# A change to a kernel

A Trainium2 kernel in Tile. Each change is traced through the code before it is run; then its result is given, and at the end why.

## The inputs

From the reference program:

~~~python
D_MODEL = 1024
BATCH = 1
SEQ = 256
DEPTH = 2
D_FF = 2816
CONV_K = 4
SSM_EXPAND = 2
SSM_INNER = SSM_EXPAND * D_MODEL
SSM_HEAD_DIM = 64
SSM_HEADS = SSM_INNER // SSM_HEAD_DIM
SSM_GROUPS = 4
SSM_STATE = 128
SSM_CONV_DIM = SSM_INNER + 2 * SSM_GROUPS * SSM_STATE
SSM_CHUNK = 128
DN_HEADS = 8
DN_HEAD_K = 128
DN_HEAD_V = 128
DN_K_DIM = DN_HEADS * DN_HEAD_K
DN_V_DIM = DN_HEADS * DN_HEAD_V
DN_CONV_DIM = 2 * DN_K_DIM + DN_V_DIM
DN_CHUNK = 64
IN_SPLIT_SIZES = (SSM_INNER, SSM_CONV_DIM, SSM_HEADS,
                  DN_CONV_DIM, DN_V_DIM, DN_HEADS, DN_HEADS,
                  D_MODEL, D_MODEL)
IN_DIM = sum(IN_SPLIT_SIZES)
EPS = 1e-6
kernel_name = "hybrid_ssd_gdn_macaron_trunk"
_drawn_inputs = setup_inputs
def setup_inputs(seed: int = 0) -> dict:
    key = jax.random.key(seed)
    k = jax.random.split(key, 23)
    f32 = jnp.float32
    def dense(kk, shape, fan_in):
        return jax.random.normal(kk, shape, f32) * fan_in ** -0.5
    def gain(kk, shape):
        return 1.0 + 0.02 * jax.random.normal(kk, shape, f32)
    def dt_bias(kk, shape):
        u = jax.random.uniform(kk, shape, f32)
        dt = jnp.exp(u * (math.log(0.1) - math.log(1e-3)) + math.log(1e-3))
        return dt + jnp.log(-jnp.expm1(-dt))
    def a_log(kk, shape):
        return jnp.log(jax.random.uniform(kk, shape, f32, 1.0, 16.0))
    L = DEPTH
    return {
        "x": jax.random.normal(k[0], (BATCH, SEQ, D_MODEL), f32),
        "ffn1_norm": gain(k[1], (L, D_MODEL)),
        "ffn1_w_in": dense(k[2], (L, D_MODEL, 2 * D_FF), D_MODEL),
        "ffn1_w_out": dense(k[3], (L, D_FF, D_MODEL), D_FF),
        "mix_norm": gain(k[4], (L, D_MODEL)),
        "w_in": dense(k[5], (L, D_MODEL, IN_DIM), D_MODEL),
        "ssm_conv_w": dense(k[6], (L, CONV_K, SSM_CONV_DIM), CONV_K),
        "ssm_conv_b": 0.02 * jax.random.normal(k[7], (L, SSM_CONV_DIM), f32),
        "ssm_dt_bias": dt_bias(k[8], (L, SSM_HEADS)),
        "ssm_a_log": a_log(k[9], (L, SSM_HEADS)),
        "ssm_d": 1.0 + 0.1 * jax.random.normal(k[10], (L, SSM_HEADS), f32),
        "ssm_norm": gain(k[11], (L, SSM_INNER)),
        "ssm_w_branch": dense(k[12], (L, SSM_INNER, D_MODEL), SSM_INNER),
        "dn_conv_w": dense(k[13], (L, CONV_K, DN_CONV_DIM), CONV_K),
        "dn_dt_bias": dt_bias(k[14], (L, DN_HEADS)),
        "dn_a_log": a_log(k[15], (L, DN_HEADS)),
        "dn_norm": gain(k[16], (L, DN_HEAD_V)),
        "dn_w_branch": dense(k[17], (L, DN_V_DIM, D_MODEL), DN_V_DIM),
        "w_out": dense(k[18], (L, D_MODEL, D_MODEL), D_MODEL),
        "ffn2_norm": gain(k[19], (L, D_MODEL)),
        "ffn2_w_in": dense(k[20], (L, D_MODEL, 2 * D_FF), D_MODEL),
        "ffn2_w_out": dense(k[21], (L, D_FF, D_MODEL), D_FF),
        "final_norm": gain(k[22], (D_MODEL,)),
    }
def setup_inputs(seed=0):
    import zlib
    import numpy as np
    out = dict(_drawn_inputs(seed))
    spreads = {}
    factors = {'ffn1_norm': 3.879,
     'ssm_conv_b': 2.948,
     'ssm_norm': 17.561,
     'dn_norm': 29.208,
     'ffn2_norm': 5.748,
     'final_norm': 7.957}
    for name, (base, spread) in spreads.items():
        noise = np.random.default_rng([zlib.crc32(name.encode()), seed]).standard_normal(out[name].shape)
        drawn = base * np.exp(spread * noise) if base else spread * noise
        out[name] = __import__('jax').numpy.asarray(drawn.astype(out[name].dtype))
    for name, factor in factors.items():
        out[name] = (out[name] * factor).astype(out[name].dtype)
    return out
~~~

## The kernel

This version passes the check below. Parts that the changes do not touch are left out, as marked.

~~~python
from contextlib import ExitStack, nullcontext
import concourse.bass as bass
import concourse.tile as tile
from concourse import mybir
from concourse._compat import with_exitstack
F32 = mybir.dt.float32
F32R = mybir.dt.float32r
I32 = mybir.dt.int32
AF = mybir.ActivationFunctionType
ALU = mybir.AluOpType
AX = mybir.AxisListType
PSUM = bass.MemoryType.PSUM
DRAM = bass.MemoryType.DRAM
P = 128
D = 1024
S = 256
DEPTH = 2
FF = 2816
EPS = 1e-6
KT = D // P
FC = FF // 256
GS = 4
LPW = 48 * 5 + 16 + 1
RPW = 112
CW = 7 * P
PRI = 400
NRAW = 5
NSPL = 5
PAIRS = tuple(range(FF // 256 - 1))
REST = tuple(p for p in range(FF // 256) if p not in PAIRS)
N_SUMS = 3 * len(PAIRS)
N_LATE = 3
EARLY = {4: 0, 8: 2, 12: 3, 16: 4}
AFTER = [1 + e * (2 * FC - 3) // (N_SUMS - N_LATE) for e in range(N_SUMS - N_LATE)] + [2 * (FC - 1)] * N_LATE
ORDER = """
z20 s z10 z11 s z21 s M k1 k0 q1 k2 k3 K10 q3 q0 K32 I v0 q2 I Q30 z30 v1 z31 v2 v3 V01 d0 d2 V23
I I d1 I I Q12 R b3/R b2/R b0/R R b1 R x00 R d3/R x01/R R P R R g10 g11 D0 E0 S0 x10 T0 D1 E1
x11 g12 o g13 S1 x20 T1 x21 N D2 E2 y S2 D3 E3 x30 x31 T2 g00 g01 g02 S3 g03 T3
""".split()
@with_exitstack
def trunk_kernel(ctx, tc, x, wst, wsm, norms, lpar, rpar, cst, out):
    nc = tc.nc
    V, A, G, PE = nc.vector, nc.scalar, nc.gpsimd, nc.tensor
    cpool = ctx.enter_context(tc.tile_pool(name="cpool", bufs=1))
    wpool = ctx.enter_context(tc.tile_pool(name="wpool", bufs=1))
    slots = ctx.enter_context(tc.tile_pool(name="slots", bufs=1))
    padp = ctx.enter_context(tc.tile_pool(name="padp", bufs=1))
    s2 = ctx.enter_context(tc.tile_pool(name="s2", bufs=9))
    sm = ctx.enter_context(tc.tile_pool(name="sm", bufs=1))
    padp.tile([P, 8], F32, name="pad")
    accp = ctx.enter_context(tc.tile_pool(name="accp", bufs=4, space=PSUM))
    trp = ctx.enter_context(tc.tile_pool(name="trp", bufs=2, space=PSUM))
    dram = ctx.enter_context(tc.tile_pool(name="dram", bufs=2, space=DRAM))
    def act(o, i, func=AF.Copy, **kw):
        return A.activation(out=o, in_=i, func=func, **kw)
    def tt(o, a, b, op):
        return V.tensor_tensor(out=o, in0=a, in1=b, op=op)
    def stt(o, a, s, b, op0, op1):
        return V.scalar_tensor_tensor(out=o, in0=a, scalar=s, in1=b, op0=op0, op1=op1)
    def ts(o, a, s1, op0, sc2=None, op1=None):
        if op1 is None:
            return V.tensor_scalar(out=o, in0=a, scalar1=s1, scalar2=None, op0=op0)
        return V.tensor_scalar(out=o, in0=a, scalar1=s1, scalar2=sc2, op0=op0, op1=op1)
    def f(ap):
        return ap.bitcast(F32)
    def tmp2(name):
        return s2.tile([P, 512], F32, tag="s2", name=name)
    turn = [0]
    def trb(name, side=None):
        if side is None:
            side = turn[0] % 2
            turn[0] += 1
        return trp.tile([P, 512], F32, tag=("tr", "tq")[side], name=name)
    def accb(name):
        return accp.tile([P, 512], F32, tag="acc", name=name)
    def small(shape, name, bufs=2):
        return sm.tile(shape, F32, tag=name, name=name, bufs=bufs)
    n_ffn = 2 + 2 * (FC - 1) + FC
    n_mix = (wst.shape[0] - 2 * DEPTH * n_ffn) // DEPTH
    def lower(w0, n):
        return (f"lower{n}", [w0 + q for q in PAIRS[2 * n : 2 * n + 2]])
# ... lines 82 to 95 left out
    for _ in range(DEPTH):
# ... lines 97 to 101 left out
        unit += n_ffn
    state = {"loaded": 0, "prepped": 0, "taken": 0, "last": None, "late": None, "hold": False, "bind": None, "middle": None, "pairs": 0}
    raws, halves, sums = {}, {}, {}
    def load(j):
# ... lines 106 to 108 left out
        if kind == "sums0":
            r = slots.tile([P, 4, 512], F32, tag=("sA", "sL")[state["pairs"] % 2], name="wpair")
            state["pairs"] += 1
            state["last"] = nc.sync.dma_start(r[:].rearrange("p b c -> p (b c)"), wst[u])
        else:
            r = wpool.tile([P, 1024], F32, tag="wraw", name="wraw", bufs=NRAW)
# ... lines 115 to 120 left out
    def prep(j):
        kind = stream[j][0]
        if kind in ("lower3", "lower4"):
            tags = ("y2", "y3") if kind == "lower3" else ("sI", "sG")
            hi, lo = (slots.tile([P, 1024], F32R, tag=t_, name="wlow") for t_ in tags)
        elif kind.startswith("lower"):
            both = slots.tile([P, 2, 1024], F32R, tag=("sJ", "sB", "sH")[int(kind[-1])], name="wlow")
            hi, lo = both[:, 0], both[:, 1]
        else:
            hi = wpool.tile([P, 1024], F32R, tag="whi", name="whi", bufs=NSPL)
            lo = wpool.tile([P, 1024], F32R, tag="wlo", name="wlo", bufs=NSPL)
        halves[j] = (hi, lo)
        if kind == "half" or kind.startswith("lower"):
            r = raws.pop(j)
            state["hi"] = act(hi[:], r[:])
            tt(lo[:], r[:], f(hi[:]), ALU.subtract)
            return
        h2, l2 = (w[:].rearrange("p (b c) -> p b c", b=2) for w in (hi, lo))
# ... lines 139 to 143 left out
        act(h2, src)
        tt(l2, src, f(h2), ALU.subtract)
        r, sm_ = sums["r"], sums["s"]
        if kind == "sums0":
            tt(sm_[:, 0], r[:, 1:2].to_broadcast([P, 2, 512]), src, ALU.subtract)
        elif kind == "sums1":
            tt(sm_[:, 1, 0], sm_[:, 0, 0], r[:, 3], ALU.subtract)
            tt(sm_[:, 1, 1], r[:, 2], sm_[:, 1, 0], ALU.add)
    def ahead(key, n, fn):
        while state[key] < min(n, len(stream)):
            with ExitStack() as order:
                if fn is prep:
                    for ins in state["bind"] or ():
                        order.enter_context(tc.issue_after(ins.ins))
                fn(state[key])
            state[key] += 1
    def take():
        j = state["taken"]
        state["taken"] = j + 1
        ahead("loaded", j + NSPL + NRAW - 1, load)
        ahead("prepped", j + 1 if state["hold"] else j + NSPL, prep)
        return halves.pop(j)
    def rsqrt(o, v, shape):
        state["pow"] = G.tensor_tensor(out=o, in0=v, in1=mhalf[:, 0:1].to_broadcast(shape), op=ALU.pow)
    def norm_vec(i):
        nw = cpool.tile([P, D], F32, tag="nw", name="nw")
        with tc.issue_after(state["last"].ins):
            nc.sync.dma_start(nw[:], norms[i].partition_broadcast(P))
        return [nw[:, n * 512 : (n + 1) * 512] for n in range(2)]
    h = cpool.tile([P, 2, D], F32, name="h")
    cs = cpool.tile([P, CW], F32, name="cs")
    row = slots.tile([1, D], F32, tag="y0", name="row")
# ... lines 176 to 184 left out
    U = cs[:, P : 2 * P]
    UU = cs[:, P : 3 * P]
    LIMN = cs[:, 3 * P : 3 * P + 64]
    LIMT = cs[:, 3 * P + 64 : 4 * P]
    SEL = [cs[:, 4 * P : 5 * P], cs[:, 5 * P : 6 * P]]
    LAST = cs[:, 6 * P : 7 * P]
    mhalf = cpool.tile([P, 1], F32, name="mhalf")
# ... lines 192 to 194 left out
    one = slots.tile([1, P], F32, tag="y1", name="one")
    V.memset(one[:], 1.0)
    def idle(n, behind=None):
        ps = trb("idle", 1)
        with tc.issue_after(behind.ins) if behind else nullcontext():
            PE.matmul(ps[:, :n], zero[:, 0:P], zero[:, :n], start=True, stop=True)
    idle(256)
    nw0 = [accb("nw0")[:] for _ in range(2)]
    for n in range(2):
        ins = PE.matmul(nw0[n], one[:], row[:, n * 512 : (n + 1) * 512], start=True, stop=True)
    idle(512, ins)
    uTh = cpool.tile([P, KT, S], F32R, name="uTh")
    uTl = cpool.tile([P, KT, S], F32R, name="uTl")
    def rstd_of(t):
        ss = small([P, 2], "ss")
        for n in (1, 0) if t else (0, 1):
            junk = tmp2("junk")
            state["sq"] = act(
                junk[:], h[:, t, n * 512 : (n + 1) * 512], AF.Square, scale=1.0 / 32.0, accum_out=ss[:, n : n + 1]
            )
        z = small([P, 2], "zz")
        ts(z[:, 0:1], ss[:, 0:1], ss[:, 1:2], ALU.add, EPS, ALU.add)
        rsqrt(z[:, 1:2], z[:, 0:1], [P, 1])
        return z[:, 1:2]
    def rms_chain(t, nw):
        r = rstd_of(t)
        hns = []
        for n in range(2):
            hn = tmp2("hn")
            ins = stt(hn[:], h[:, t, n * 512 : (n + 1) * 512], r, nw[n], ALU.mult, ALU.mult)
            hns.append(hn)
        return ins, hns
    def turn_in(t, hns, behind=None):
        for n in range(2):
            bank = trb("hnT", t)
            with tc.issue_after(behind.ins) if behind else nullcontext():
                for k in range(4):
                    ins = PE.transpose(bank[:, k * P : (k + 1) * P], hns[n][:, k * P : (k + 1) * P], ident)
            state["turned"] = ins
            oh = uTh[:, 4 * n : 4 * n + 4, t * P : (t + 1) * P]
            ol = uTl[:, 4 * n : 4 * n + 4, t * P : (t + 1) * P]
            bv = bank[:].rearrange("p (k t) -> p k t", k=4)
            done = [act(oh, bv), tt(ol, bv, f(oh), ALU.subtract)]
        return done
    def norm_in(nw, add, lead=2):
        for t in range(2):
            with tc.high_priority(offset=PRI):
                add(t)
                ins, hns = rms_chain(t, nw)
                if t == 1:
                    state["late"] = hns
                else:
                    square = state["sq"]
# ... lines 248 to 252 left out
    def first_norm(nw):
        with tc.high_priority(offset=PRI):
            done = turn_in(0, rms_chain(0, nw)[1])
            idle(512, state["turned"])
        with tc.issue_after(done[0].ins), tc.issue_after(done[1].ins):
            ahead("prepped", 1, prep)
        with tc.high_priority(offset=PRI), tc.issue_after(state["hi"].ins):
            ins, state["late"] = rms_chain(1, nw)
        with tc.issue_after(ins.ins):
            ahead("prepped", 2, prep)
    def mm3(ps, lh, ll, rh, rl, start, stop, shared=False):
        PE.matmul(ps, lh, rh, start=start, stop=False, skip_group_check=shared)
        PE.matmul(ps, lh, rl, start=False, stop=False, skip_group_check=shared)
        return PE.matmul(ps, ll, rh, start=False, stop=stop, skip_group_check=shared)
    def mm3w(ps, wh, wl, mh, ml, start, stop, shared=False):
        PE.matmul(ps, wh, mh, start=start, stop=False, skip_group_check=shared)
        PE.matmul(ps, wh, ml, start=False, stop=False, skip_group_check=shared)
        return PE.matmul(ps, wl, mh, start=False, stop=stop, skip_group_check=shared)
    def tok_half(ps, t, k0, w):
        wh, wl = w
        for kt in (k0, k0 + 1):
            cs_ = slice((kt - k0) * 512, (kt - k0 + 1) * 512)
            ts_ = slice(t * P, (t + 1) * P)
            ins = mm3(ps[t][:], uTh[:, kt, ts_], uTl[:, kt, ts_], wh[:, cs_], wl[:, cs_], kt == 0, kt == KT - 1)
        return ins
    def first_chunk(ps):
        state["hold"] = True
        ws = [take() for _ in range(3)]
        ins = tok_half(ps, 0, 0, ws[0])
        with tc.high_priority(offset=PRI):
            done = turn_in(1, state["late"], ins)
        state["late"] = None
        with tc.issue_after(done[0].ins):
            ws.append(take())
        state["hold"] = False
        ins = tok_half(ps, 0, 2, ws[1])
        with tc.issue_after(ins.ins):
            for t, q in ((0, 2), (1, 0), (1, 1), (1, 2), (0, 3), (1, 3)):
                tok_half(ps, t, 2 * q, ws[q])
    def tok_chunk(ps, ks):
        ws = [(k, take()) for k in ks[::2]]
        for t, (k0, w) in [(t, w) for t in range(2) for w in ws]:
            ins = tok_half(ps, t, k0, w)
            if state["late"] and k0 == 4:
                with tc.high_priority(offset=PRI):
                    turn_in(1, state.pop("late"), ins)
                state["late"] = None
        state["unit"] = ins
    def behind_unit():
        return tc.issue_after(state["unit"].ins)
    def chan_chunk(ps, between=None):
        ws = [take(), take()]
# ... lines 305 to 343 left out
    def adder(po):
        def add(t):
            for n in (1, 0) if t else (0, 1):
                hv = h[:, t, n * 512 : (n + 1) * 512]
                stt(hv, po[t][n][:], 0.5, hv, ALU.mult, ALU.add)
        return add
    def close(po, stat, n_k, nw):
        out_chunks(po, stat, list(range(2)), n_k - 1, group=2)
        out_chunks(po, stat, list(range(2, n_k - NSPL)), n_k - 1)
        state["hold"] = True
        out_chunks(po, stat, list(range(n_k - NSPL, n_k)), n_k - 1, group=NSPL)
        norm_in(nw, adder(po))
    def ffn(nxt):
        n_p, n_r = len(PAIRS), len(REST)
        sums["s"] = slots.tile([P, 2, 2, 512], F32, tag="sB", name="sums")
        kept = [slots.tile([P, 2 * n_r + n_p // 2, S], F32R, tag=t_, name="gh") for t_ in ("sE", "sF")]
# ... lines 360 to 362 left out
        def split(k, bv):
            act(gh[:, k : k + 2], bv)
            tt(gl[:, k : k + 2], bv, f(gh[:, k : k + 2]), ALU.subtract)
        blk = {}
        def blocks(p):
            blk[p] = slots.tile([P, 7, P], F32, tag=("y0", "y1")[PAIRS.index(p) % 2], name="blk")
            return blk[p][:, 0:2], blk[p][:, 4::2]
        def block_sums(p):
            x, i = blk.pop(p), PAIRS.index(p)
            tt(x[:, 2], x[:, 0], x[:, 4], ALU.add)
            tt(x[:, 0:4:3], x[:, 0:2], x[:, 1:3], ALU.subtract)
            tt(x[:, 5], x[:, 6], x[:, 3], ALU.add)
            ab[i] = slots.tile([P, 2, 7, P], F32R, tag=("sC", "sD")[i % 2], name="ab")
            hi, lo = ab[i][:, 0], ab[i][:, 1]
            act(hi, x[:])
            tt(lo, x[:], f(hi), ALU.subtract)
            for a_, v in zip(a12, (hi, lo)):
                act(a_[:, i], f(v[:, 6]))
# ... lines 381 to 385 left out
        gt = []
        with tc.high_priority(offset=PRI):
            for t in range(2):
                sg = tmp2("sg")
# ... lines 390 to 392 left out
        def first_pair(behind):
            bank = trb("gT", 1)
            with tc.high_priority(offset=PRI):
                with tc.issue_after(behind.ins):
                    for k in range(2):
                        for t in range(2):
                            PE.transpose(
                                bank[:, k * S + t * P : k * S + (t + 1) * P], gt[t][:, k * P : (k + 1) * P], ident
                            )
                for k, d in enumerate(blocks(0)):
                    act(d, bank[:, k * S : (k + 1) * S].rearrange("p (t i) -> p t i", t=2))
                block_sums(0)
# ... lines 405 to 419 left out
        for c in range(FC - 1):
# ... lines 421 to 425 left out
            for a in range(2):
                pc = trb("fc", 0)
                chan_chunk(pc, first_pair if c == a == 0 else None)
                sg = s2.tile([P, S], F32, tag="ca", name="sg", bufs=2)
# ... lines 430 to 449 left out
        def hv(t, n):
            return h[:, t, n * 512 : (n + 1) * 512]
        b7, b6 = extra
        with tc.high_priority(offset=PRI):
            u = tmp2("u2")
            act(u[:], po[1][0][:])
# ... lines 456 to 459 left out
            for o, v in ((hv(0, 0), w), (hv(0, 1), w), (hv(1, 1), u)):
                state["bind"] = [stt(o, v[:], 0.5, o, ALU.mult, ALU.add)]
        def stat(k, t):
            return gh[:, k, t * P : (t + 1) * P], gl[:, k, t * P : (t + 1) * P]
# ... lines 464 to 495 left out
    def mixer(l, nxt):
        with tc.issue_after(state["last"].ins):
            lp = cpool.tile([P, LPW], F32, tag="lp", name="lp")
            nc.sync.dma_start(lp[:], lpar[l])
            rp = cpool.tile([P, RPW], F32, tag="rp", name="rp")
            nc.sync.dma_start(rp[:], rpar[l].partition_broadcast(P))
            wsr = s2.tile([P, KT, 48], F32, tag="s2", name="wsr")
            nc.sync.dma_start(wsr[:], wsm[l])
        wsc = cpool.tile([P, KT, 2, 48], F32R, tag="wsc", name="wsc")
        act(wsc[:, :, 0], wsr[:])
        tt(wsc[:, :, 1], wsr[:], f(wsc[:, :, 0]), ALU.subtract)
        snw = lp[:, 240:256]
        dnw = lp[:, 256:257]
# ... lines 509 to 512 left out
        def tok_unit(key, part, done):
            if part != 1:
                open_[key] = [accb("t0"), accb("t1")]
            tok_chunk(open_[key], range(KT) if part is None else range(4 * part, 4 * part + 4))
            if part != 0:
                for t in range(2):
                    done(t, open_[key][t])
        def z_unit(g, part):
            if part != 1:
                yz[g] = slots.tile([P, 2, 512], F32, tag=f"y{g}", name="yz")
            tok_unit(("z", g), part, lambda t, ps: act(yz[g][:, t, :], ps[:], AF.Silu))
        def conv(ps, ti, dest, bias):
            cp = lp[:, 5 * ti : 5 * ti + 5]
            ca = s2.tile([P, S], F32, tag="ca", name="ca", bufs=2)
            if bias:
                act(ca[:], ps, AF.Identity, scale=cp[:, 3:4], bias=cp[:, 4:5])
            else:
                act(ca[:], ps, AF.Copy, scale=cp[:, 3:4])
            for j in range(1, 4):
                stt(ca[:, j:], ps[:, : S - j], cp[:, 3 - j : 4 - j], ca[:, j:], ALU.mult, ALU.add)
            act(dest, ca[:].rearrange("p (c i) -> p c i", c=4), AF.Silu)
        z_unit(0, None)
# ... lines 535 to 539 left out
        rows = sm.tile([40, 2, P], F32, tag="rows", name="rows", bufs=1)
        rdram = dram.tile([40, S], F32, tag="rdram", name="rdram")
        gbt = []
        def scalars():
# ... lines 544 to 548 left out
            smT = s2.tile([96, S], F32, tag="s2", name="smT")
# ... lines 550 to 554 left out
            ps_ = s2.tile([P, 2, 48], F32, tag="s2", name="ps_")
# ... lines 556 to 558 left out
            scr = s2.tile([P, 5, 2, 40], F32, tag="s2", name="scr")
            xb, ax, z, s_, q_ = (scr[:, i] for i in range(5))
            tt(xb, pv[:, :, 0:40], rp[:, None, 0:40].to_broadcast([P, 2, 40]), ALU.add)
            act(dq[:, :, 8:16], pv[:, :, 40:48], AF.Tanh, scale=0.5)
            ts(dq[:, :, 8:16], dq[:, :, 8:16], 0.5, ALU.mult, 0.5, ALU.add)
            ea = small([P, 40], "ea", 1)
            act(ea[:], alog, AF.Exp)
            stt(ax, xb, -1.0, xb, ALU.mult, ALU.max)
            act(z, ax, AF.Exp, scale=-1.0)
            ts(s_, z, 2.0, ALU.add)
            V.reciprocal(out=s_, in_=s_)
            tt(s_, s_, z, ALU.mult)
            tt(q_, s_, s_, ALU.mult)
            ts(z, q_, 1.0 / 15.0, ALU.mult)
            for d_ in (13.0, 11.0, 9.0, 7.0, 5.0, 3.0):
                stt(z, z, 1.0 / d_, q_, ALU.add, ALU.mult)
            stt(z, z, 1.0, s_, ALU.add, ALU.mult)
            ts(ax, xb, 0.0, ALU.max)
            stt(sp[:], z, 2.0, ax, ALU.mult, ALU.add)
            stt(la[:], sp[:], -1.0, ea[:, None, :].to_broadcast([P, 2, 40]), ALU.mult, ALU.mult)
            yield
            psr = trb("psr")
# ... lines 581 to 602 left out
        kP = slots.tile([P, 4, 4, 2, 64], F32, tag="sA", name="kP")
        qP = slots.tile([P, 4, 4, 2, 64], F32, tag="sB", name="qP")
        Q = slots.tile([P, 16, P], F32, tag="sC", name="Q")
        AT = slots.tile([P, 16, P], F32, tag="sD", name="AT")
        T = slots.tile([P, 16, P], F32, tag="sE", name="T")
        TT = slots.tile([P, 16, P], F32, tag="sF", name="TT")
        with tc.issue_after(state["pow"].ins):
            for z in (Q, AT, T, TT):
                G.memset(z[:], 0.0)
        dT = slots.tile([P, 16, 64], F32, tag="sI", name="dT")
        dN = slots.tile([P, 16, 64], F32, tag="y3", name="dN")
        kd = slots.tile([P, 3, 4, P], F32, tag="sG", name="kd")
        vb = slots.tile([P, 4, 4, P], F32, tag="sH", name="vb")
# ... lines 616 to 623 left out
        def masks():
            for hp in range(4):
                gb = s2.tile([P, 2, 4, 64], F32, tag="s2", name="gb")
# ... lines 627 to 631 left out
            for hp in range(4):
                hc = slice(4 * hp, 4 * hp + 4)
                for a in range(2):
                    rows_ = slice(64 * a, 64 * a + 64)
                    tt(
                        dT[rows_, hc], gbt[hp][rows_, a],
                        Gp[rows_, hp, :, None].to_broadcast([64, 4, 64]), ALU.subtract,
                    )
                    V.tensor_copy(egl[:, 2 * hp + a, :], gbt[hp][:, a, :, 63])
            for p0 in (0, 8):
                pr = slice(p0, p0 + 8)
                tt(dN[:, pr], dT[:, pr], LIMN[:, None, :].to_broadcast([P, 8, 64]), ALU.max)
                tt(dT[:, pr], dT[:, pr], LIMT[:, None, :].to_broadcast([P, 8, 64]), ALU.min)
                act(dN[:, pr], dN[:, pr], AF.Exp, scale=-1.0)
                act(dT[:, pr], dT[:, pr], AF.Exp)
            act(egl[:], egl[:], AF.Exp)
            lb = trb("lb")
            PE.matmul(lb[:, 0:32], LAST, ac[:, 0, 0:32], start=True, stop=True)
            tt(dE[:], lb[:, 0:32], ac[:, 0, 0:32], ALU.subtract)
            act(dE[:], dE[:], AF.Exp)
            act(eA[:], ac[:, 1, 0:32], AF.Exp)
            act(eG[:], Gp, AF.Exp)
        def turned(src, hp):
            bank = trb("turned")
            for c in range(4):
                PE.transpose(bank[:, c * P : (c + 1) * P], src[:, hp, c].rearrange("p a i -> p (a i)"), ident)
            nb = small([P, 4], "nb")
            junk = tmp2("x2")
            for c in range(4):
                sl = slice(c * P, (c + 1) * P)
                act(junk[:, sl], bank[:, sl], AF.Square, accum_out=nb[:, c : c + 1])
            return bank, nb
        def own(bank, x, y, hp):
            for c in range(4):
                for a in range(2):
                    PE.matmul(
                        bank[64 * a : 64 * a + 64, c * 64 : (c + 1) * 64], x[:, hp, c, a, :], y[:, hp, c, a, :],
                        start=True, stop=True,
                    )
        qev = {}
        def k_unit(hp):
# ... lines 673 to 676 left out
            def rest():
                ktb, nb = turned(kP, hp)
                yield
                ts(kq[:, hp], nb[:], EPS, ALU.add)
                c1 = small([P, 4], "c1")
                V.reciprocal(out=c1[:], in_=kq[:, hp])
                tt(c1[:], c1[:], Bp[:, hp], ALU.mult)
                stt(c3n[:, hp], c1[:], -1.0, eG[:, hp], ALU.mult, ALU.mult)
                kkb = trb("kkb")
                own(kkb, kP, kP, hp)
                kk = s2.tile([P, 4, 64], F32, tag="s2", name="kk")
# ... lines 688 to 698 left out
        def q_unit(hp):
# ... lines 700 to 703 left out
            def rest():
                _, nb = turned(qP, hp)
                yield
                ts(oe[:, hp], nb[:], EPS, ALU.add, EPS * 128.0, ALU.mult)
                qkb = trb("qkb")
                own(qkb, kP, qP, hp)
                for a in range(2):
                    rows_ = slice(64 * a, 64 * a + 64)
                    qk = qkb[rows_, 0:256].rearrange("p (c i) -> p c i", c=4)
                    tt(AT[rows_, 4 * hp : 4 * hp + 4, rows_], dT[rows_, 4 * hp : 4 * hp + 4], qk, ALU.mult)
                yield
            return rest()
        def v_unit(hp):
            ps = accb("vv")
            chan_chunk(ps)
            vP = s2.tile([P, 4, 2, 64], F32, tag="s2", name="vP")
            for a in range(2):
                conv(ps[:, a * S : (a + 1) * S], 16 + 2 * hp + a, vP[:, :, a, :], False)
            def rest():
                vtb = trb("vtb")
                for c in range(4):
                    PE.transpose(vtb[:, c * P : (c + 1) * P], vP[:, c].rearrange("p a i -> p (a i)"), ident)
                yield
                for c in range(4):
                    act(vb[:, c, hp, :], vtb[:, c * P : (c + 1) * P], scale=c2[:, hp, c : c + 1])
                yield
            return rest()
        def invert():
            dq1 = dram.tile([P, 16, 16], F32, tag="dq1", name="dq1")
            dq2 = dram.tile([P, 2, 16, 16], F32, tag="dq2", name="dq2")
            for b in range(8):
                r0 = 16 * b
                nc.sync.dma_start(dq1[r0 : r0 + 16].rearrange("pr r s -> r pr s"), Q[r0 : r0 + 16, :, r0 : r0 + 16])
            X = s2.tile([P, 16, 16], F32, tag="s2", name="X")
            X2 = s2.tile([P, 2, 16, 16], F32, tag="s2", name="X2")
            with tc.issue_after(qev["ins"].ins):
                V.memset(X2[:], 0.0)
                V.memset(X2[:].rearrange("p a r s -> p (a r s)")[:, 0:256:17], 1.0)
# ... lines 742 to 745 left out
            for c in range(15):
                n, m = 15 - c, c + 1
                t_ = tp[:, : n * m].rearrange("p (a b) -> p a b", a=n)
                tt(t_, X[:, c + 1 :, c : c + 1].to_broadcast([P, n, m]), Tl[:, c : c + 1, 0:m].to_broadcast([P, n, m]), ALU.mult)
                tt(Tl[:, c + 1 :, 0:m], Tl[:, c + 1 :, 0:m], t_, ALU.subtract)
            V.tensor_copy(X2[:, 1].rearrange("p r s -> p s r"), X2[:, 0])
            nc.sync.dma_start(dq2[:], X2[:])
            for b in range(8):
                r0 = 16 * b
                nc.sync.dma_start(T[r0 : r0 + 16, :, r0 : r0 + 16], dq2[r0 : r0 + 16, 0].rearrange("pr r s -> r pr s"))
                nc.sync.dma_start(TT[r0 : r0 + 16, :, r0 : r0 + 16], dq2[r0 : r0 + 16, 1].rearrange("pr r s -> r pr s"))
            yield
            def half_mm(bank, i, lhsT, rhs, w=64):
                for r in (0, 64):
                    PE.matmul(bank[r : r + 64, i * w : (i + 1) * w], lhsT[:, r : r + 64], rhs, start=True, stop=True)
            def first(name, o):
                outs = []
                for half in range(2):
                    yb = trb(name)
                    for i in range(8):
                        pr = 8 * half + i
                        half_mm(
                            yb, i, Q[:, pr, :],
                            TT[:, pr, :].rearrange("p (b o s) -> p b o s", b=64 // o, o=2)[:, :, 1, :],
                        )
                    y = tmp2("Y")
                    act(y[:], yb[:])
                    outs.append(y)
                return outs
            def second(name, ys, half):
                wb = trb(name)
                for i in range(8):
                    half_mm(wb, i, T[:, 8 * half + i, :], ys[half][:, i * 64 : (i + 1) * 64])
                return wb
            ys = first("yb", 16)
            yield
            for half in range(2):
                p0 = 8 * half
                wb = second("wb", ys, half)
                for b in range(4):
                    r0 = 32 * b
                    act(
                        TT[r0 : r0 + 16, p0 : p0 + 8, r0 + 16 : r0 + 32],
                        wb[r0 : r0 + 16].rearrange("p (x b s) -> p x b s", x=8, b=4)[:, :, b, :],
                        scale=-1.0,
                    )
                    V.transpose(T[r0 : r0 + 32, p0 : p0 + 8, r0 : r0 + 32], TT[r0 : r0 + 32, p0 : p0 + 8, r0 : r0 + 32])
            yield
            ys = first("yb2", 32)
            yield
            for half in range(2):
                p0 = 8 * half
                wb = second("wb2", ys, half)
                for b in range(2):
                    r0 = 64 * b
                    act(
                        TT[r0 : r0 + 32, p0 : p0 + 8, r0 + 32 : r0 + 64],
                        wb[r0 : r0 + 32].rearrange("p (x b s) -> p x b s", x=8, b=2)[:, :, b, :],
                        scale=-1.0,
                    )
            yield
        so4 = small([P, 4, 4], "so4", 1)
        def recur():
            St = slots.tile([P, 2, 4, P], F32, tag="sI", name="St")
            for c in range(4):
                if c > 0:
                    ksb = trb("ksb")
                    qsb = trb("qsb")
                    for src, bank in ((kP, ksb), (qP, qsb)):
                        for hp in range(4):
                            for a in range(2):
                                PE.matmul(
                                    bank[64 * a : 64 * a + 64, hp * P : (hp + 1) * P],
                                    src[:, hp, c, a, :], St[:, a, hp, :], start=True, stop=True,
                                )
                    rh = tmp2("rh")
                    os_ = tmp2("os")
                    for hp in range(4):
                        state["rec"] = stt(
                            rh[:, hp * P : (hp + 1) * P], ksb[:, hp * P : (hp + 1) * P], c3n[:, hp, c : c + 1],
                            vb[:, c, hp, :], ALU.mult, ALU.add,
                        )
                    for hp in range(4):
                        act(os_[:, hp * P : (hp + 1) * P], qsb[:, hp * P : (hp + 1) * P], scale=eG[:, hp, c : c + 1])
                    rv = rh[:]
                    yield
                else:
                    rv = vb[:, 0].rearrange("p h d -> p (h d)")
                vnb = trb("vnb")
                for hp in range(4):
                    PE.matmul(vnb[:, hp * P : (hp + 1) * P], TT[:, 4 * hp + c, :], rv[:, hp * P : (hp + 1) * P], start=True, stop=True)
                vn = tmp2("vn")
                act(vn[:], vnb[:])
                yield
                if c < 3:
                    sbk = [trb("sb0"), trb("sb1")]
                    for hp in range(4):
                        for a in range(2):
                            PE.matmul(
                                sbk[a][:, hp * P : (hp + 1) * P],
                                kd[64 * a : 64 * a + 64, c, hp, :], vn[64 * a : 64 * a + 64, hp * P : (hp + 1) * P],
                                start=True, stop=True,
                            )
                    for a in range(2):
                        if c == 0:
                            act(St[:, a].rearrange("p h d -> p (h d)"), sbk[a][:])
                        else:
                            for hp in range(4):
                                sv = sbk[a][:, hp * P : (hp + 1) * P]
                                stt(St[:, a, hp, :], St[:, a, hp, :], egl[:, 2 * hp + a, c : c + 1], sv, ALU.mult, ALU.add)
                ob = trb("ob")
                for hp in range(4):
                    PE.matmul(ob[:, hp * P : (hp + 1) * P], AT[:, 4 * hp + c, :], vn[:, hp * P : (hp + 1) * P], start=True, stop=True)
                ov = vb[:, c].rearrange("p h d -> p (h d)")
                if c > 0:
                    tt(ov, ob[:], os_[:], ALU.add)
                else:
                    act(ov, ob[:])
                o2 = tmp2("o2")
                act(o2[:], ov, AF.Square)
                so = small([P, 4], "so")
                V.tensor_reduce(out=so[:], in_=o2[:].rearrange("p (h d) -> p h d", h=4), axis=AX.X, op=ALU.add)
                stt(so[:], so[:], 1.0 / 128.0, oe[:, :, c], ALU.mult, ALU.add)
                rsqrt(so4[:, c], so[:], [P, 4])
                yield
                tt(vb[:, c], vb[:, c], so4[:, c, :, None].to_broadcast([P, 4, P]), ALU.mult)
        def drain(g):
            for _ in g:
                pass
        def zd_unit(hp):
            ps = accb("zd")
            chan_chunk(ps)
            act(late["zdT"][:, 2 * hp : 2 * hp + 2, :].rearrange("p h t -> p (h t)"), ps[:], AF.Silu)
        def bc_unit(i, dst):
            ps = accb("bc")
            chan_chunk(ps)
            for a in range(2):
                conv(ps[:, a * S : (a + 1) * S], 24 + 2 * i + a, dst[:, 2 * i + a].rearrange("p (c i) -> p c i", c=4), True)
        late = {}
        def bcm(i):
            if "BC" not in late:
                late["BC"] = slots.tile([P, 8, S], F32, tag="sC", name="BC")
            bc_unit(i, late["BC"])
        def zdm(i):
            if "zdT" not in late:
                late["zdT"] = slots.tile([P, 8, S], F32, tag="sJ", name="zdT")
            zd_unit(i)
        def ssd_pre():
            BT, CT = late["BC"][:, 0:4], late["BC"][:, 4:8]
            cbt = slots.tile([P, 3 * GS, P], F32, tag="sF", name="cbt")
            late["cb10"] = cb10 = cbt[:, 2 * GS :]
            late["cbm"] = cbm = cbt[:, : 2 * GS].rearrange("p (g t) l -> p g t l", g=GS)
            for gg in range(2):
                cb0 = trb("cb0")
                for g in range(2):
                    PE.matmul(cb0[:, g * S : (g + 1) * S], BT[:, 2 * gg + g, 0:P], CT[:, 2 * gg + g, :], start=True, stop=True)
                cv = cb0[:].rearrange("p (g t l) -> p g t l", g=2, t=2)
                act(cb10[:, 2 * gg : 2 * gg + 2], cv[:, :, 1])
                tt(cbm[:, 2 * gg : 2 * gg + 2, 0], cv[:, :, 0], U[:, None, :].to_broadcast([P, 2, P]), ALU.mult)
            cb1 = trb("cb1")
            for g in range(GS):
                PE.matmul(cb1[:, g * P : (g + 1) * P], BT[:, g, P : 2 * P], CT[:, g, P : 2 * P], start=True, stop=True)
            tt(cbm[:, :, 1], cb1[:].rearrange("p (g l) -> p g l", g=GS), U[:, None, :].to_broadcast([P, GS, P]), ALU.mult)
            yield
        xsT = {}
        decs = {}
        def decay(g):
            dc = slots.tile([P, 8, 2, P], F32, tag=("sL", "sA", "sB")[g % 3], name="dc")
            nc.sync.dma_start(
                dc[:].rearrange("p h t l -> p (h t l)"),
                rdram[8 * g : 8 * g + 8].rearrange("a b -> (a b)").partition_broadcast(P),
            )
            with tc.issue_after(state["rec"].ins):
                tt(
                    dc[:], dc[:],
                    ac[:, :, 8 * g : 8 * g + 8].rearrange("p t h -> p h t")[:, :, :, None].to_broadcast([P, 8, 2, P]),
                    ALU.subtract,
                )
            dv = dc[:].rearrange("p h t l -> p (h t l)")
            ts(dv, dv, 0.0, ALU.min)
            act(dv, dv, AF.Exp)
            decs[g] = dc
        def masked(g):
            dc = decs[g]
            tt(dc[:], dc[:], late["cbm"][:, g, None].to_broadcast([P, 8, 2, P]), ALU.mult)
        def xs_unit(g, i):
            if i == 0:
                xsT[g] = slots.tile([P, 4, S], F32, tag=("sK", "sG")[g % 2], name="xsT")
            ps = accb("xs")
            chan_chunk(ps)
            for a in range(2):
                conv(
                    ps[:, a * S : (a + 1) * S], 32 + 4 * g + 2 * i + a,
                    xsT[g][:, 2 * i + a].rearrange("p (c i) -> p c i", c=4), True,
                )
        def ssd(g):
            dc = decs[g]
            hs = slice(8 * g, 8 * g + 8)
            def bc8(ap):
                return ap[:, :, None].to_broadcast([P, 8, 64])
            def v8(ap):
                return ap.rearrange("p (h d) -> p h d", h=8)
            xd, xt = [], []
            for t in range(2):
                xb_ = trb("xsb")
                with behind_unit():
                    for k in range(4):
                        PE.transpose(xb_[:, k * P : (k + 1) * P], xsT[g][:, k, t * P : (t + 1) * P], ident)
                d1 = tmp2("xD")
                d2 = tmp2("xdt")
                tt(v8(d1[:]), v8(xb_[:]), bc8(dsk[:, hs]), ALU.mult)
                tt(v8(d2[:]), v8(xb_[:]), bc8(sp[:, t, hs]), ALU.mult)
                xd.append(d1)
                xt.append(d2)
            xe = tmp2("xe")
            tt(v8(xe[:]), v8(xt[0][:]), bc8(dE[:, hs]), ALU.mult)
            yield
            for t in range(2):
                yb = trb("ydb")
                with behind_unit():
                    for hh in range(8):
                        for r in (0, 64):
                            PE.matmul(
                                yb[r : r + 64, hh * 64 : (hh + 1) * 64], dc[:, hh, t, r : r + 64],
                                xt[t][:, hh * 64 : (hh + 1) * 64], start=True, stop=True,
                            )
                tt(xd[t][:], xd[t][:], yb[:], ALU.add)
            yob = trb("yob")
            PE.matmul(yob[:], late["cb10"][:, g, :], xe[:], start=True, stop=True)
            yo = tmp2("yo")
            tt(v8(yo[:]), v8(yob[:]), bc8(eA[:, hs]), ALU.mult)
            tt(xd[1][:], xd[1][:], yo[:], ALU.add)
            ss = small([P, 2], "sss")
            for t in range(2):
                yv = yz[g][:, t, :]
                state["rec"] = tt(yv, yv, xd[t][:], ALU.mult)
                jk = tmp2("jk")
                act(jk[:], yv, AF.Square, accum_out=ss[:, t : t + 1])
            ts(ss[:], ss[:], 1.0 / 512.0, ALU.mult, EPS, ALU.add)
            rr = small([P, 2], "srr")
            rsqrt(rr[:], ss[:], [P, 2])
            for t in range(2):
                yv = yz[g][:, t, :]
                act(yv, yv, scale=rr[:, t : t + 1])
            yield
        tg = {}
        def gate(s_, u):
            if s_ not in tg:
                tg[s_] = slots.tile([P, KT, S], F32, tag=("sD", "sE")[s_], name="tg")
            ps = accb("g")
            chan_chunk(ps)
            act(tg[s_][:, 2 * u : 2 * u + 2, :].rearrange("p k t -> p (k t)"), ps[:], AF.Tanh, scale=0.5)
        brT = {}
        def dn_T(hp):
            bank = trb("oT")
            bv = bank[:].rearrange("p (a c i) -> p a c i", a=2, c=4)
            for c in range(4):
                PE.transpose(bv[:, :, c, :], vb[:, c, hp, :], ident)
            og = tmp2("og")
            stt(og[:], bank[:], dnw, late["zdT"][:, 2 * hp : 2 * hp + 2, :].rearrange("p h t -> p (h t)"), ALU.mult, ALU.mult)
            oh = s2.tile([P, 2, S], F32R, tag="s2", name="bh")
            ol = s2.tile([P, 2, S], F32R, tag="s2", name="bl")
            act(oh[:].rearrange("p a t -> p (a t)"), og[:])
            tt(ol[:].rearrange("p a t -> p (a t)"), og[:], f(oh[:]).rearrange("p a t -> p (a t)"), ALU.subtract)
            brT[("d", hp)] = (oh, ol)
        def ss_T(j):
            bank = trb("yT")
            g, k0 = j // 2, (j % 2) * 2
            for k in range(2):
                for t in range(2):
                    c0 = (k0 + k) * P
                    PE.transpose(bank[:, k * S + t * P : k * S + (t + 1) * P], yz[g][:, t, c0 : c0 + P], ident)
            oh = s2.tile([P, 2, S], F32R, tag="s2", name="bh")
            ol = s2.tile([P, 2, S], F32R, tag="s2", name="bl")
            for k in range(2):
                w = snw[:, 2 * j + k : 2 * j + k + 1]
                act(oh[:, k], bank[:, k * S : (k + 1) * S], scale=w)
                stt(ol[:, k], bank[:, k * S : (k + 1) * S], w, f(oh[:, k]), ALU.mult, ALU.subtract)
            brT[("s", j)] = (oh, ol)
        def branch(kind, n, mk):
            ps = [accb("b") for _ in range(4)]
            mk_at = 1
            for j in range(n):
                while mk_at < min(j + 2, n):
                    mk(mk_at)
                    mk_at += 1
                oh, ol = brT.pop((kind, j))
                ws = [take(), take()]
                for b in range(4):
                    for k, (wh, wl) in enumerate(ws):
                        for a in range(2):
                            c0 = (2 * b + a) * P
                            state["unit"] = mm3w(
                                ps[b][:, a * S : (a + 1) * S], wh[:, c0 : c0 + P], wl[:, c0 : c0 + P],
                                oh[:, k], ol[:, k], j == 0 and k == 0 and a == 0, j == n - 1 and k == 1, True,
                            )
            return ps
        def pair(v, b):
            return v[:, 2 * b : 2 * b + 2, :].rearrange("p k t -> p (k t)")
        def dn_branch():
            ps = branch("d", 4, dn_T)
            for b in range(4):
                v = pair(tg[1], b)
                stt(v, v, 1.0, ps[b][:], ALU.add, ALU.mult)
        sc, inv, rc = scalars(), invert(), recur()
        units = {"k": k_unit, "q": q_unit, "v": v_unit}
        rests, heads = {}, {}
        def step(name):
# ... lines 1054 to 1097 left out
            elif kind == "y":
                with behind_unit():
                    ss_T(0)
            elif kind == "N":
# ... lines 1102 to 1105 left out
        mh = slots.tile([P, KT, S], F32R, tag="sJ", name="mh")
        ml = slots.tile([P, KT, S], F32R, tag="sH", name="ml")
        with tc.high_priority(offset=PRI):
            for b in range(4):
                g, m = pair(tg[0], b), pair(tg[1], b)
                stt(g, g, 1.0, ps[b][:], ALU.add, ALU.mult)
                tt(m, m, g, ALU.add)
                act(pair(mh, b), m)
                tt(pair(ml, b), m, f(pair(mh, b)), ALU.subtract)
        po = [[accb("o"), accb("o")] for _ in range(2)]
        def stat(k, t):
            return mh[:, k, t * P : (t + 1) * P], ml[:, k, t * P : (t + 1) * P]
        close(po, stat, 8, nxt)
    first_norm(nw0)
    def rest_of_constants():
        with tc.issue_after(state["last"].ins):
            nc.sync.dma_start(cs[:, P:CW], cst[:, P:CW])
        return norm_vec(1)
# ... lines 1124 to 1129 left out
    for t in range(2):
        ss = small([P, 2], "ss")
        o = [tmp2("fo") for _ in range(2)]
        def add(n, bank, b=0, w=512):
            c0 = n * 512 + b
            return stt(h[:, t, c0 : c0 + w], bank[:, b : b + w], 0.5, h[:, t, c0 : c0 + w], ALU.mult, ALU.add)
        def square(n, acc, b=0, w=512):
            junk = tmp2("junk")
            act(junk[:, :w], h[:, t, n * 512 + b : n * 512 + b + w], AF.Square, scale=1.0 / 32.0, accum_out=acc)
        def weigh(n, b=0, w=512):
            c0 = n * 512 + b
            return tt(o[n][:, b : b + w], h[:, t, c0 : c0 + w], nw[n][:, b : b + w], ALU.mult)
        z = small([P, 2], "zz")
        if t == 0:
            for n in range(2):
                add(n, po[0][n])
                square(n, ss[:, n : n + 1])
                weigh(n)
            ts(z[:, 0:1], ss[:, 0:1], ss[:, 1:2], ALU.add, EPS, ALU.add)
        else:
            add(1, po[1][1])
# ... lines 1151 to 1154 left out
            weigh(0, 0, 256)
            ins = ts(z[:, 0:1], ss[:, 0:1], ss[:, 1:2], ALU.add, EPS, ALU.add)
            with tc.issue_after(ins.ins):
                add(0, end, 256, 256)
            last = small([P, 2], "srr")
# ... lines 1160 to 1163 left out
        for n in (1, 0):
            if n:
                ts(o[n][:], o[n][:], z[:, 1:2], ALU.mult)
            else:
                act(o[n][:], o[n][:], scale=z[:, 1:2])
            nc.sync.dma_start(out[t * P : (t + 1) * P, n * 512 : (n + 1) * 512], o[n][:])
def _layout(inp):
    import numpy as np
    f32 = np.float32
    def cols(w):
        n = w.shape[1] // 512
        a = w.reshape(2, 4, P, n, 512)
        return a.transpose(3, 0, 2, 1, 4).reshape(2 * n, P, 2048)
    def chans(w):
        n = w.shape[1] // 256
        return w.reshape(8, P, n, 256).transpose(2, 1, 0, 3).reshape(n, P, 2048)
    def rows(w):
        n = w.shape[0] // 256
        return w.reshape(n, 2, P, 1024).transpose(0, 2, 1, 3).reshape(n, P, 2048)
    wst, wsm, lpar, rpar, norms = [], [], [], [], []
    for l in range(DEPTH):
        def ffn(wi, wo):
            gate, up = wi[:, :FF], wi[:, FF:]
            wst.append(cols(np.concatenate([gate[:, :256], up[:, :256]], axis=1)))
            both = np.stack([gate[:, 256:].reshape(D, -1, P), up[:, 256:].reshape(D, -1, P)], axis=2)
            wst.append(chans(both.reshape(D, -1)))
            wst.append(rows(wo))
# ... lines 1191 to 1213 left out
        cw = np.zeros((48, P, 5), f32)
        dc = inp["dn_conv_w"][l]
        sc = inp["ssm_conv_w"][l]
        sb = inp["ssm_conv_b"][l]
        order = [(dc, 1024, 8, None), (dc, 0, 8, None), (dc, 2048, 8, None), (sc, 2048, 8, sb), (sc, 0, 16, sb)]
        i = 0
        for cwt, c0, n, bias in order:
# ... lines 1221 to 1240 left out
    U = (i[:, None] <= i[None, :]).astype(f32)
# ... lines 1242 to 1258 left out
def kernel(**inputs):
# ... lines 1260 to 1265 left out
    for name in ("x", "wst", "wsm", "norms", "lpar", "rpar", "cst"):
        a = np.ascontiguousarray(laid[name])
        arrays[f"in_{name}_dram"] = a
        args.append(nc.dram_tensor(f"in_{name}_dram", a.shape, mybir.dt.from_np(a.dtype), kind="ExternalInput").ap())
    args.append(nc.dram_tensor("out_dram", (S, D), F32, kind="ExternalOutput").ap())
    with tile.TileContext(nc) as tc:
        trunk_kernel(tc, *args)
    r = run_bass_kernel_spmd(nc, [arrays], core_ids=[0])
    return r.results[0]["out_dram"].reshape(1, S, D)
~~~

## The check

Each version is built for the chip and then run in the instruction-level simulator with its race detector on. The run must end, and the outputs must be finite and agree with the reference within bounds. A version can fail by a data race, a semaphore race, a deadlock, NaN or inf, wrong values, a read of memory that it has not written, or a refusal by the build. The simulator fills memory that was never written with NaN and refuses most reads of bytes that still belong to an earlier tile. Tile gives a tile its slot at its first write; tiles of one tag take their slots in the order in which the code first writes them, while other ready work may be reordered; a deadlock over slots is found when the kernel is built. The race detector takes semaphore waits and drains, with what follows from them, as order. Queue order serves between TensorE's matmuls and transposes, except in the row-tile case below; on another engine it does not order a compute instruction's write after an earlier compute instruction's read, whatever the distance. It also counts as data races, when nothing orders them, two engines on one PSUM bank and 32-partition quadrant, reads included; two matmuls from different row tiles of one tiling mode into one bank and quadrant; and two Pool instructions in which different Q7 cores both read or both write the same 16 partitions, the cores being counted from each operand's start partition. A wait on an engine's compute instruction covers its earlier compute instructions. Most reads of SBUF or PSUM bytes last written under another tensor's name are refused, padding included.

## Change 1, to the kernel above

~~~diff
--- before.py
+++ after.py
@@ -34,8 +34,8 @@
 AFTER = [1 + e * (2 * FC - 3) // (N_SUMS - N_LATE) for e in range(N_SUMS - N_LATE)] + [2 * (FC - 1)] * N_LATE
 ORDER = """
 z20 s z10 z11 s z21 s M k1 k0 q1 k2 k3 K10 q3 q0 K32 I v0 q2 I Q30 z30 v1 z31 v2 v3 V01 d0 d2 V23
-I I d1 I I Q12 R b3/R b2/R b0/R R b1 R x00 R d3/R x01/R R P R R g10 g11 D0 E0 S0 x10 T0 D1 E1
-x11 g12 o g13 S1 x20 T1 x21 N D2 E2 y S2 D3 E3 x30 x31 T2 g00 g01 g02 S3 g03 T3
+I I d1 I I Q12 R D0 b3/R b2/R b0/R R b1 R x00 R d3/R x01/R R P R D1 R E0 g10 g11 S0 x10 T0
+x11 E1 g12 o g13 S1 x20 T1 x21 N D2 E2 y S2 D3 E3 x30 x31 T2 g00 g01 g02 S3 g03 T3
 """.split()
 @with_exitstack
 def trunk_kernel(ctx, tc, x, wst, wsm, norms, lpar, rpar, cst, out):
@@ -789,7 +789,7 @@
                         wb[r0 : r0 + 16].rearrange("p (x b s) -> p x b s", x=8, b=4)[:, :, b, :],
                         scale=-1.0,
                     )
-                    V.transpose(T[r0 : r0 + 32, p0 : p0 + 8, r0 : r0 + 32], TT[r0 : r0 + 32, p0 : p0 + 8, r0 : r0 + 32])
+                    state["rec"] = V.transpose(T[r0 : r0 + 32, p0 : p0 + 8, r0 : r0 + 32], TT[r0 : r0 + 32, p0 : p0 + 8, r0 : r0 + 32])
             yield
             ys = first("yb2", 32)
             yield
@@ -835,7 +835,7 @@
                 for hp in range(4):
                     PE.matmul(vnb[:, hp * P : (hp + 1) * P], TT[:, 4 * hp + c, :], rv[:, hp * P : (hp + 1) * P], start=True, stop=True)
                 vn = tmp2("vn")
-                act(vn[:], vnb[:])
+                state["vn"] = act(vn[:], vnb[:])
                 yield
                 if c < 3:
                     sbk = [trb("sb0"), trb("sb1")]
@@ -922,12 +922,12 @@
                     ALU.subtract,
                 )
             dv = dc[:].rearrange("p h t l -> p (h t l)")
-            ts(dv, dv, 0.0, ALU.min)
-            act(dv, dv, AF.Exp)
+            with tc.issue_after(state["vn"].ins):
+                act(dv, dv, AF.Exp)
             decs[g] = dc
         def masked(g):
             dc = decs[g]
-            tt(dc[:], dc[:], late["cbm"][:, g, None].to_broadcast([P, 8, 2, P]), ALU.mult)
+            stt(dc[:], dc[:], 1.0, late["cbm"][:, g, None].to_broadcast([P, 8, 2, P]), ALU.min, ALU.mult)
         def xs_unit(g, i):
             if i == 0:
                 xsT[g] = slots.tile([P, 4, S], F32, tag=("sK", "sG")[g % 2], name="xsT")
~~~

### Trace

1. Diff, in order.
 - `ORDER`: `D0` moves from after `g11` to just after the first `R`. `D1` moves to between the eleventh and twelfth `R`. `E0` follows the last `R`, and `E1` goes after `x11`. Tags touched: "sL", "sA", and readers of `cbm` in "sF".
 - `invert`: the result of `V.transpose` is kept as `state["rec"]`. No buffer changes.
 - `recur`: `act(vn[:], vnb[:])` is kept as `state["vn"]`.
 - `decay`: `ts(dv, dv, 0.0, ALU.min)` is removed. The Exp is traced under `tc.issue_after(state["vn"].ins)`.
 - `masked`: `tt(..., ALU.mult)` becomes `stt(dc[:], dc[:], 1.0, cbm..., ALU.min, ALU.mult)`.
 The body of `step` is left out. From the names, `R` is read as one advance of `rc`, `I` of `inv`, `P` as `ssd_pre`, `D`, `E` and `S` as `decay`, `masked` and `ssd`.

2. Count of `R`. `recur` yields twice at c = 0 (after `vn`, after `rsqrt`) and three times at each of c = 1, 2, 3, so 2 + 9 = 11 yields, with a twelfth advance to finish. Both ORDER strings hold twelve: the first `R`, `b3/R`, `b2/R`, `b0/R`, `R`, one after `b1`, one after `x00`, `d3/R`, `x01/R`, one more, then two after `P`. The count agrees.

3. Does `D1` take "sA" while `kP` is still read? `kP` holds "sA". Its last reader is `own` in the q rests or the `ksb` matmuls at c = 3. Advances 1 and 2 cover c = 0, 3 to 5 c = 1, 6 to 8 c = 2, and advance 9 emits the c = 3 `ksb` and `qsb` matmuls. Advance 10 makes `vn`, and 11 the output and `rsqrt`. `D1` stands after advance 11. The twelfth advance only runs `tt(vb[:, c], vb[:, c], so4...)`, which does not touch `kP`. All readers are emitted before the new tile's first write, so its release can be met. This closes.

4. Does `D0` find "sL" free? The printed users of "sL" are `wpair` in `load` and dc for g = 0 and g = 3. The earlier `wpair` readers belong to the previous ffn, in `prep` (partly left out) and its sums. Any use inside the left-out lines of `invert` would end with `I`: `invert` has five printed yields (after the T loads, yb, wb, yb2, wb2), and six `I` precede the first `R`. dc of g = 0 then lives from `D0` to `T0`, and `D3` comes after `S2`. No printed tile of that tag lies between.

5. Can the `D1` DMA, waiting on the sync queue, starve what it waits for? It waits for the advance-9 matmuls. The weight loads behind it on `nc.sync` serve units later than those matmuls in code order; loads for earlier units were issued ahead of it. `D0` waits on last-ffn readers and on the `rdram` write. No cycle appears in the printed lines.

6. Sources for `D0`. `rdram` and `ac` come from `scalars`, partly left out. `recur` already needs `c3n`, `oe` and `eG`, built from the same scalars, and `masks` reads `ac` before `dE`. `M` precedes the first `R` by a whole line. The tile framework tracks the `rdram` write against the DMA read, so a semaphore orders them.

7. `state["rec"]` at `D0`. Advance 1 covers c = 0 up to `vn`; the `stt` that sets `rec` runs only for c > 0. So `rec` is the last `V.transpose` of `invert`, half = 1, b = 3, a Vector instruction already emitted. Without that hunk, layer 0 would have no key here. `state["vn"]` is set in advance 1, just before `D0`. At `D1`, `rec` is the c = 3 `rh` instruction and `vn` that of advance 10. All edges point backwards on one engine: no cycle, no missing key.

8. `cbm` before `E0` and `E1`. `P` follows advance 10, the last reader of `TT` in "sF" (`TT[:, 4 * hp + c, :]` for `vnb`). `E0` is after `P`, `E1` is after `x11`, and `S0` and `S1` come after their masks. BC in "sC" is read by `P` as before. Order holds.

9. New operands of `stt`. Both tensor inputs are fp32 in SBUF over all 128 partitions, start quadrant 0, with an immediate scalar 1.0. The shape [P, 8, 2, P] has three free dims, and t and l of `cbm` are contiguous, so in1 is in effect a zero step of 8 over 256. The in-place output matches in0 exactly. Vector takes min and mult. Nothing illegal shows. PSUM is not involved.

10. Range of the Exp. `dc` first holds the row cumulative sum at l, from `rdram`, minus `ac` at the partition's s. Question: how large is it when s > l? The log decay is `la = -sp*ea`, negative, so the sum falls with index. For l < s the difference is positive, at most the total decay of the 128-token chunk (`dE` uses LAST with `ac[:, 0]`, and `eA` uses `ac[:, 1]`, so the sums are per chunk). The removed `ts` clamped exactly this half to 0.

11. Numbers. `a_log` is log of uniform(1, 16), so `ea` is 1 to 16. `dt_bias` is the inverse softplus of dt in 0.001 to 0.1, that is about -6.9 to -2.25. The projection `w_in` has fan-in scaling on an RMS-normalised input with gain about 1, so it adds about N(0, 1). For dt = 0.1 the mean softplus is near 0.15. With ea = 16 the chunk total is 127 × 2.4, about 300. fp32 exp overflows above about 88.7. The condition is roughly ea × dt > 0.45. For log-uniform dt and uniform ea its share is the average of ln(ea/4.5)/4.6 over ea from 4.5 to 16, weighted by range: about 0.13. Of 32 heads × 2 layers, about eight pass the limit. The corner s = 127, l = 0 of such heads is exp(100 to 300) = +inf.

12. Does the inf reach the output? `masked` computes min(inf, 1) = 1, then multiplies by `cbm`, which is 0 below the diagonal through `U`. The product is 0, never inf × 0. For s <= l the exponent is at most 0 and the value is unchanged, up to rounding near 1. So `ssd` reads the same finite numbers, and the final values would agree. The inf lives only in dc between the Exp and `masked`, but it is there: an ACTIVATE writes inf into SBUF and `stt` reads it. The Trainium skill does not give the Exp saturation value for large finite inputs, only that +Inf gives +Inf; IEEE exp gives inf.

13. Correction to the weight of step 12: harmless arithmetic afterwards does not remove the non-finite tile. Where finiteness is demanded of intermediate results too, `act(dv, dv, AF.Exp)` of an affected group is the first place that breaks it, on every schedule and with the drawn inputs.

14. Weighing. Slots, stream order, and the new `rec` and `vn` edges all close. The one exposed place is the unclamped Exp in `decay`, which overflows for several heads. The outputs stay finite, so a pass remains possible if only outputs are tested. The forecast is a stop on inf on the way, at the Exp or its reader in `masked`.

Verdict before the run: it produces NaN or inf (chance of passing: 36 in 100).

### Result

The version produced NaN or inf.

~~~text
NonfiniteError: dt.float32@dc_4937_set:[[2048, 128], [1, 2048]]_acted has 195 nonfinite elements, 0.0743865966796875%
~~~

## Trying a fix

Steps 11 to 13 found it. The message's 195 nonfinite elements, 0.0744% of 128 × 2048, lie in the `dc` tile written by `act(dv, dv, AF.Exp)`. A repair must bound the exponent before that Exp; the min in `masked` comes too late.

~~~diff
--- before.py
+++ after.py
@@ -923,4 +923,5 @@
                 )
             dv = dc[:].rearrange("p h t l -> p (h t l)")
+            ts(dv, dv, 0.0, ALU.min)
             with tc.issue_after(state["vn"].ins):
                 act(dv, dv, AF.Exp)
~~~

With the exponent at most 0, every Exp result is finite and near or below 1, and `masked` keeps its own harmless min. The clamp works in place on Vector between the subtraction and the Exp and takes no slot. The early `D0` and `D1`, the `vn` edge and the fused `stt` remain. The stopped run may have hidden a later fault in these, but their operands and slot releases close in the printed code. Chance of passing: 91 in 100.

The patched version passed the check.

The run confirms that a clamp in front of the Exp removes the non-finite values; the patched version was not run on a chip. It cures the fault and adds no `issue_after` edge. It gives up the Vector pass that the change saved, and leaves the min with 1.0 in `masked` with little or nothing to do. That line could go back to a plain `ALU.mult`. The moved `D0` and `D1` passed together with the other hunks.

## Why change 1 failed

The deciding rule comes from the message and the check: a non-finite result of an ACTIVATE on the way fails, whatever later code makes of it. Before the change, `ts(dv, dv, 0.0, ALU.min)` in front of the Exp kept every exponent at or below 0.

By the code's arithmetic the outputs of the failing version would stay finite, so likely only the checker objects. The Trainium skill's page on ScalarE activation tables gives a large finite input to the function's high saturation cubic; +Inf is a separate special case. What a chip would write there depends on that table.

The trace in hindsight. Steps 10 to 13 decided it and hold: the sign of the difference, the size of the exponent, then inf in `dc` before `masked`. One detail of step 6 is false, without effect on the verdict: `oe` is built in `q_unit` from `nb`, the squares of q, not from the scalars. Recounted: twelve `R` in the new `ORDER`, five printed yields in `invert` against six `I` (lines 742 to 745, inside `invert`, are left out), 127 × 2.4 = 305.

The result settles the doubt of step 12 for the simulator: Exp of a large finite input gives a non-finite value, and the check stops there. Step 2 rested on a guess about `step`, steps 4 and 6 on left-out lines. The patched version keeps the new `ORDER`, the `rec` and `vn` edges and the fused `stt`, and it passed, which supports steps 3 to 5 and 7 to 9 and the order claimed in step 6, in the simulator.

To carry over. When a clamp is moved from before an Exp to after it, compute the largest unclamped exponent with the drawn inputs, masked-out elements included, because a later min or zero mask does not stop a check on intermediates.
